# A change to a kernel

A Trainium2 kernel in raw Bass. Each change is traced through the code before it is run; then its result is given, and at the end why.

## The inputs

From the reference program:

~~~python
D_MODEL = 1024
BATCH = 1
SEQ = 2048
DEPTH = 2
N_A_LAYERS = DEPTH // 2
N_B_LAYERS = DEPTH - N_A_LAYERS
CONV_WIDTH = 3
N_HEADS = 8
HEAD_DIM = 64
ATT_WIDTH = N_HEADS * HEAD_DIM
Q_BLOCK = 128
RMS_EPS = 1e-6
DEPTH_2 = 1
D_MIX = 1024
POOL_WINDOWS = (2, 4, 8, 16)
POOL_WIDTH = 512
POOL_GROUP = POOL_WIDTH // len(POOL_WINDOWS)
N_KV_HEADS = 2
ATTN_WIDTH = N_HEADS * HEAD_DIM
KV_WIDTH = N_KV_HEADS * HEAD_DIM
N_IDX_HEADS = 8
IDX_DIM = 64
TOPK_MAX = 256
ROPE_THETA = 10000.0
EPS = 1e-6
SPLITS = (POOL_WIDTH, POOL_WIDTH, ATTN_WIDTH, KV_WIDTH, KV_WIDTH, ATTN_WIDTH,
          N_IDX_HEADS * IDX_DIM, IDX_DIM, N_IDX_HEADS)
D_IN_PROJ = 2888
_drawn_inputs = setup_inputs
def setup_inputs(seed=0):
    out = dict(first_inputs(seed))
    for name, value in second_inputs(seed + 1).items():
        if name != "x":
            out[name + "_2"] = value
    return out
def setup_inputs(seed=0):
    import zlib
    import numpy as np
    out = dict(_drawn_inputs(seed))
    spreads = {}
    factors = {'norm_kv': 6.591, 'norm_b': 6.823, 'b_ada_2': 5.373, 'q_norm_w_2': 8.0, 'k_norm_w_2': 8.0}
    for name, (base, spread) in spreads.items():
        noise = np.random.default_rng([zlib.crc32(name.encode()), seed]).standard_normal(out[name].shape)
        drawn = base * np.exp(spread * noise) if base else spread * noise
        out[name] = __import__('jax').numpy.asarray(drawn.astype(out[name].dtype))
    for name, factor in factors.items():
        out[name] = (out[name] * factor).astype(out[name].dtype)
    return out
~~~

## The kernel

This version passes the check below. Parts that the changes do not touch are left out, as marked.

~~~python
import math
import concourse.bass as bass
import numpy as np
from concourse import mybir
from collections import namedtuple
from contextlib import ExitStack, contextmanager
F32 = mybir.dt.float32
F32R = mybir.dt.float32r
ALU = mybir.AluOpType
ACT = mybir.ActivationFunctionType
P = 128
SEQ, DM = 2048, 1024
TILES = SEQ // P
KC = DM // P
NT = SEQ // 512
# ... lines 16 to 19 left out
    def sb(self, name, shape, dt=F32):
        return self.ctx.enter_context(self.nc.sbuf_tensor("s_" + name, shape, dt, side=self.side))
    def ps(self, name, shape, dt=F32):
# ... lines 23 to 26 left out
PART = HALF_SEQ // 2
# ... lines 28 to 50 left out
    for slot, of in ((M.A11_B11, one[0]), (M.A21, two[0]), (M.A22_T4, two[1]), (M.A12_B21, one[1])):
        eng.dma_start(raw[:, slot], of).then_inc(landed, 16)
def phase_mixer(nc, sem, x, norm_a, w_in_a, conv_a, w_out_a, ident, xt_hi, xt_lo, early_raw, late_raw, x_late, y_t, y_out, space, landed, split, next_product, acc, pt, rows):
# ... lines 54 to 57 left out
    PAIRS = TILES // 4
# ... lines 59 to 63 left out
    with ExitStack() as ctx:
        al = Alloc(nc, ctx)
# ... lines 66 to 83 left out
        first = al.sb("mx_first", [P, PART])
# ... lines 85 to 93 left out
        ps = [*(of[:].rearrange("p (a n) -> p a n", a=2) for of in acc), *(of[:].rearrange("p a k n -> p a (k n)") for of in pt)]
        x_in = [sem(f"nx_x_in{j}") for j in range(2)]
        norm_in, ready = sem("nx_norm_in"), sem("nx_ready")
        squared, rooted, inverted, normed = sem("nx_squared"), sem("nx_rooted"), sem("nx_inverted"), sem("nx_normed")
# ... lines 98 to 103 left out
        cw_in, summed, hi_done, lo_done, product = sem("mx_cw_in"), sem("mx_summed"), sem("mx_hi_done"), sem("mx_lo_done"), sem("mx_product")
# ... lines 105 to 314 left out
        def _(dve):
            def norm(i):
# ... lines 317 to 354 left out
            def add_up(g, n):
# ... lines 356 to 359 left out
                if n == 1:
                    dve.wait_ge(summed, 4 * g + 1)
# ... lines 362 to 364 left out
                if n == 3:
                    dve.wait_ge(summed, 4 * g + 2)
                    ins = nc.vector.tensor_tensor(w[:, M.S4_B22], w[:, M.A12_B21], w[:, M.S2_T2], ALU.subtract)
                ins.then_inc(summed, 1)
# ... lines 369 to 380 left out
            def combine(g, m):
# ... lines 382 to 385 left out
                if m == M.S2_T2:
                    dve.wait_ge(first_kept, g + 1)
                    nc.vector.tensor_tensor(u2[:], b, first[:], ALU.add).then_inc(u2_made, 1)
# ... lines 389 to 391 left out
                if m == M.A12_B21:
                    nc.vector.tensor_tensor(upper[:, 0:PART], b, first[:], ALU.add).then_inc(c11_left, 1)
# ... lines 394 to 587 left out
    def at(name, offset, slot, shape, dt=F32):
# ... lines 589 to 591 left out
def make_factors(nc, dve, slot, done, before, b12):
# ... lines 593 to 595 left out
    dve.wait_ge(done, before + 2)
    nc.vector.tensor_tensor(slot(M.S2_T2), slot(M.S4_B22), slot(M.S1_T1), ALU.subtract).then_inc(done, 1)
    dve.wait_ge(done, before + 3)
    nc.vector.tensor_tensor(slot(M.A22_T4), slot(M.S2_T2), slot(M.A12_B21), ALU.subtract).then_inc(done, 1)
class ProjectSpace:
    MOD = 3 * DM // 2
    STEPS = 2 * KC
    AHEAD_BLOCKS = ((slice(0, 3), slice(3, KH)), (slice(0, KH),))
    def __init__(self, nc, sem, at_hi):
        KB = 1024
        S, UNIT = 8 * KB, P // 2
        hi, lo, rest = (at_hi + n * MULTS * S for n in range(3))
        block = [P, KH, PART]
        def at(name, offset, shape, dt=F32):
# ... lines 610 to 614 left out
        self.first, self.u2 = (at(of, hi + 3 * S + (4 + 2 * n) * KB, [P, PART]) for n, of in enumerate(("first", "u2")))
# ... lines 616 to 627 left out
        self.scale, self.c_col, self.ones, self.oa_small = small[:, 0:2 * KC], small[:, 2 * KC:3 * KC], small[:, 3 * KC:3 * KC + 1], small[:, 3 * KC + 1:]
        self.w_in, self.norms_in = [sem(f"pb_w_in{j}") for j in range(2)], sem("pb_norms_in")
        self.scaled, self.summed, self.w_hi_done, self.w_lo_done = sem("pb_scaled"), sem("pb_summed"), sem("pb_w_hi"), sem("pb_w_lo")
# ... lines 631 to 645 left out
    def scale_weights(self, nc, act, g, half):
        M = Strassen
        act.wait_ge(self.w_in[g % 2], 64 * (g // 2 + 1))
        act.wait_ge(self.norms_in, 32)
        first, last = ((M.A11_B11, M.A21), (M.A12_B21, M.A22_T4))[half]
# ... lines 651 to 654 left out
    def add_up(self, nc, dve, g, n):
# ... lines 656 to 660 left out
        if n == 1:
            dve.wait_ge(self.summed, 4 * g + 1)
# ... lines 663 to 665 left out
        if n == 3:
            dve.wait_ge(self.summed, 4 * g + 2)
            ins = nc.vector.tensor_tensor(w[:, M.S4_B22], w[:, M.A12_B21], w[:, M.S2_T2], ALU.subtract)
        ins.then_inc(self.summed, 1)
    def split_hi(self, nc, act, g, m):
        act.wait_ge(self.summed, 4 * (g + 1))
# ... lines 672 to 715 left out
def out_a_programs(nc, sem, x, y_t, y_stored, ident, space, landed, split, product, acc, pt, x1, h_late, proj, weights, norms, c_in, w_ada, b_ada, mod_kept):
# ... lines 717 to 720 left out
    PAIRS = TILES // 2
# ... lines 722 to 727 left out
    added, squared, rooted = sem("oa_added"), sem("oa_squared"), sem("oa_rooted")
# ... lines 729 to 737 left out
    def sync(sp):
# ... lines 739 to 750 left out
        for n in range(TILES):
# ... lines 752 to 764 left out
            if n == 9:
# ... lines 766 to 769 left out
                with nc.allow_non_contiguous_dma(reason="a norm's weight, once"):
                    for which, norm in enumerate(norms):
                        sp.dma_start(proj.scale[:, which * KC:which * KC + KC], norm.rearrange("(k p) -> p k", p=P)).then_inc(proj.norms_in, 16)
# ... lines 773 to 777 left out
    def gpsimd(pool):
        nc.gpsimd.memset(eps, EPS).then_inc(ready, 1)
        nc.gpsimd.memset(proj.ones, 1.0).then_inc(proj.mod_ready, 1)
# ... lines 781 to 783 left out
    def scalar(act):
# ... lines 785 to 792 left out
        def stats(n):
# ... lines 794 to 798 left out
            nc.scalar.activation(xn[:, j], xin[:, j], ACT.Square, accum_out=ss[:, j:j + 1]).then_inc(squared, 1)
            act.wait_ge(squared, n + 1)
            nc.scalar.activation(root[:, j:j + 1], ss[:, j:j + 1], ACT.Sqrt, bias=eps, scale=1.0 / DM).then_inc(rooted, 1)
# ... lines 802 to 844 left out
    def vector(dve):
# ... lines 846 to 854 left out
        def norm(n):
            j = n % DEEP
            dve.wait_ge(rooted, n + 1)
# ... lines 858 to 926 left out
def project_programs(nc, sem, proj, acc, pt, weights, h_late, out_t, mod_kept, mod_row, next_space):
# ... lines 928 to 938 left out
    first, u2, u3, upper, lower, mod, ones, MOD = proj.first, proj.u2, proj.u3, proj.upper, proj.lower, proj.mod, proj.ones, proj.MOD
    u4 = upper[:, PART:]
    sums, turned = ([of[:].rearrange(f"{dims} -> p a ({inner})", a=2) for of in banks] for banks, dims, inner in ((acc, "p (a n)", "n"), (pt, "p a k n", "k n")))
    ps = [sums[0], turned[0], sums[1], turned[1]]
    PAIRS = TILES // 4
# ... lines 944 to 948 left out
    opened, upper_out, lower_out = sem("pb_opened"), next_space.upper_out, next_space.lower_out
# ... lines 950 to 953 left out
    def sync(sp):
# ... lines 955 to 964 left out
        def store_upper(g):
# ... lines 966 to 970 left out
            sp.dma_start(out_v[2 * STORED_AT[p], h], upper[:]).then_inc(upper_out, 16)
# ... lines 972 to 978 left out
        for g in range(GROUPS):
# ... lines 980 to 987 left out
            if g == 2:
                for j in range(2):
                    sp.wait_ge(proj.late_out[j], 16 * (PAIRS - 1))
# ... lines 991 to 1006 left out
        next_space.load_first(sp, out_t, (upper_out, 16 * END), product, MULTS * END)
        store_upper(END)
        sp.wait_ge(mod_out, 16)
        sp.wait_ge(product, MULTS * END + MULTS)
        next_space.load_values(sp, out_t, 0)
# ... lines 1012 to 1017 stand in the diff
        def late_split(m):
            act.wait_ge(product, MULTS * LAST + m + 1)
            if m >= AHEAD:
                act.wait_ge(late_in[m], 16)
# ... lines 1022 to 1027 left out
        def keep_first(g):
# ... lines 1029 to 1031 left out
            nc.scalar.activation(first[:], bank_of(ps, g, M.A11_B11), ACT.Copy).then_inc(first_kept, 1)
# ... lines 1033 to 1066 left out
    def vector(dve):
# ... lines 1068 to 1075 left out
        def combine(g, m):
# ... lines 1077 to 1080 left out
            if m == M.S2_T2:
                dve.wait_ge(first_kept, g + 1)
                nc.vector.tensor_tensor(u2[:], b, first[:], ALU.add).then_inc(u2_made, 1)
            if m == M.S1_T1:
                dve.wait_ge(u2_made, g + 1)
                if g:
                    dve.wait_ge(upper_out, 16 * g)
                nc.vector.tensor_tensor(u4, b, u2[:], ALU.add).then_inc(u4_made, 1)
            if m == M.A12_B21:
                nc.vector.tensor_tensor(upper[:, 0:PART], b, first[:], ALU.add).then_inc(c11_left, 1)
# ... lines 1091 to 1131 left out
    def tensor(pe):
# ... lines 1133 to 1142 left out
        pe.wait_ge(proj.taken, 3 * TILES // 4 + 6 * PAIRS)
# ... lines 1144 to 1179 left out
class SecondOutSpace:
    AC = 4
    DEEP = 4
    EARLY = 2
    def __init__(self, nc, sem, right):
        at, KB, AC, D = nc.alloc_sbuf_tensor_at, 1024, self.AC, self.DEEP
# ... lines 1186 to 1189 left out
        base = nc.sbuf_base + 2 * KC * SEQ * 4
# ... lines 1191 to 1195 left out
        self.norms, self.norms_s = (at("s_pr_" + of, [P, 2], F32, offset=base + 44 * KB + 256 + n * 32) for n, of in enumerate(("norms", "norms_s")))
# ... lines 1197 to 1204 left out
        self.cols_in, self.norms_in, self.scale_made = sem("ob_cols_in"), sem("pr_norms_in"), sem("ob_scale_made")
# ... lines 1206 to 1229 left out
HD = 64
HEADS = 8
CHUNK = 512
class FirstHeads:
    def __init__(self, nc, sem, base):
# ... lines 1235 to 1245 left out
        self.upper_out, self.lower_out = sem("pb_upper_out"), sem("pb_lower_out")
# ... lines 1247 to 1249 left out
    def load_first(self, sp, kvqg_t, stored, product, before):
# ... lines 1251 to 1253 left out
        sp.wait_ge(product, before + M.S2_T2 + 1)
# ... lines 1255 to 1262 left out
    def split_first_high(self, nc, act, product, before):
        act.wait_ge(product, before)
# ... lines 1265 to 1276 left out
def phase_stick(nc, sem, kvqg_t, o_t, ident, loaded, space, w_out_b, x1, mod_row, norm_w, head_norms):
    SCALE = HD ** -0.5
    PAIRS = HEADS // 2
    PIECE = CHUNK
    PIECES = SEQ // PIECE
    DEEP = 3
    units = [(pair, qb, at, n) for pair in range(PAIRS) for qb in range(TILES) for at, n in chunks_of(qb)]
    U = len(units)
    EACH = U // PAIRS
    weights_at = [EACH + n for n in (12, 16, 20, 24)]
    outputs_at = [U - n for n in (7, 4)]
# ... lines 1288 to 1292 left out
    block_of, n_blocks, diagonals = {}, 0, {}
    for u in range(U):
        if opens(u):
            diagonals[u] = len(diagonals)
        block_of[u] = n_blocks
# ... lines 1298 to 1304 stand in the diff
    turns, turn_of = [], {}
    for t in range(-2, U + 2):
        if 0 <= t < U:
            for s in range(2):
                turn_of["unit", t, s] = len(turns)
# ... lines 1310 to 1313 left out
    with ExitStack() as ctx:
        al = Alloc(nc, ctx)
# ... lines 1316 to 1346 left out
        def _(sp):
            def load(pair, piece):
                n, cols = pair * PIECES + piece, piece_cols(piece)
                sp.wait_ge(kl_done, n - PIECES + 1)
                sp.dma_start(k_raw[:, cols], rows[0, pair][:, cols]).then_inc(k_in[piece], 16)
                sp.wait_ge(ql_done, n - PIECES + 1)
                sp.dma_start(q_raw[:, cols], rows[2, pair][:, cols]).then_inc(q_in[piece], 16)
                sp.wait_ge(stepped, n - PIECES + 1)
# ... lines 1355 to 1367 left out
            with nc.allow_non_contiguous_dma(reason="a few values of each channel, once"):
                for n, of in enumerate((mod_row[DM:2 * DM], norm_w, mod_row[0:DM])):
                    sp.dma_start(space.cols[:, n], of.rearrange("(k p) -> p k", p=P)).then_inc(space.cols_in, 16)
                for n, of in enumerate(head_norms):
                    w = of.rearrange("(p a) -> p a", a=1)
                    for at in range(0, P, 32):
                        half = at % HD
                        sp.dma_start(space.norms[at:at + 32, n:n + 1], w[half:half + 32]).then_inc(space.norms_in, 16)
                        sp.dma_start(space.norms_s[at:at + 32, n:n + 1], w[half ^ 32:(half ^ 32) + 32]).then_inc(space.norms_in, 16)
            for pair in range(PAIRS):
# ... lines 1378 to 1381 left out
                if pair == PAIRS - 1:
                    sp.wait_ge(kl_done, PAIRS * PIECES)
                    sp.wait_ge(ql_done, PAIRS * PIECES)
                    sp.wait_ge(o_out[0], 16 * PAIRS)
# ... lines 1386 to 1406 left out
        def _(act):
            def split(n, pair, piece):
                j, cols = pair % 2, piece_cols(piece)
                if n == 0:
                    return
                if pair >= 2:
                    act.wait_ge(z_ready, 2 * EACH * (pair - 1))
                act.wait_ge(k_in[piece], 16 * (pair + 1))
                nc.scalar.activation(k_hi[:, j, cols], k_raw[:, cols], ACT.Copy).then_inc(kh_done, 1)
                act.wait_ge(q_in[piece], 16 * (pair + 1))
                nc.scalar.activation(q_hi[:, j, cols], q_raw[:, cols], ACT.Copy).then_inc(qh_done, 1)
# ... lines 1418 to 1423 left out
            def leave(u, s):
                n = units[u][3]
                act.wait_ge(turned, 2 * u + s + 1)
                if u == 0:
                    act.wait_ge(loaded.upper_out, 16 * TILES)
# ... lines 1429 to 1460 left out
        def _(dve):
            dve.wait_ge(edge_set, 1)
            def split(n, pair, piece):
                j, cols = pair % 2, piece_cols(piece)
                if n:
                    dve.wait_ge(kh_done, n + 1)
                    nc.vector.tensor_tensor(loaded.k_lo_of(pair)[:, cols], k_raw[:, cols], k_hi[:, j, cols].bitcast(F32), ALU.subtract).then_inc(kl_done, 1)
                    dve.wait_ge(qh_done, n + 1)
                    nc.vector.tensor_tensor(q_lo[:, j, cols], q_raw[:, cols], q_hi[:, j, cols].bitcast(F32), ALU.subtract).then_inc(ql_done, 1)
                dve.wait_ge(v_in[piece], 16 * (pair + 1))
                if pair:
                    dve.wait_ge(v_turned, n - PIECES + 1)
                nc.vector.tensor_tensor(v_step[:, cols], v_raw[:, j, cols], v_raw[:, j, 1 + cols.start:1 + cols.stop],
                                        ALU.subtract).then_inc(stepped, 1)
# ... lines 1475 to 1525 left out
        def _(pe):
# ... lines 1527 to 1563 left out
            def weigh(u):
                pair, qb, at, n = units[u]
                o = o_ps[block_of[u] % 2]
                pe.wait_ge(p_ready, 2 * u + 2)
                pe.wait_ge(v_left, pair * PIECES + qb * P // PIECE + 1)
                if opens(u) and block_of[u] >= 2:
                    pe.wait_ge(o_left, block_of[u] - 1)
                for c in range(0, n, P):
                    for s in range(2):
                        rows_s = slice(s * HD, s * HD + HD)
                        ins = nc.tensor.matmul(o[rows_s, 0:P], v_nat[:, pair % 2, (at + c) // P, rows_s], prob[:, u % DEEP, s, c:c + P],
                                               start=opens(u) and c == 0, stop=closes(u) and c + P == n)
                ins.then_inc(weighed, 1)
            for t in range(-2, U + 2):
                if 0 <= t + 2 < U:
                    scores(t + 2)
# ... lines 1580 to 1589 stand in the diff
    BY_DVE, BY_ACT = (0, 1, 2), (4, 5, 6, 7, 3)
    BESIDE = len(BY_ACT) - 1
    with ExitStack() as ctx:
        al = Alloc(nc, ctx)
# ... lines 1594 to 1603 left out
        product, added, weighted, squared = sem("ob_product"), sem("ob_added"), sem("ob_weighted"), sem("ob_squared")
# ... lines 1605 to 1648 left out
        def _(act):
# ... lines 1650 to 1654 left out
            def squares(t):
# ... lines 1656 to 1659 left out
                nc.scalar.activation(junk[:], space.x_of(t), ACT.Square, accum_out=ss[:, j, 0:1]).then_inc(squared, 1)
                act.wait_ge(squared, 2 * t + 1)
                nc.scalar.activation(root[:, j, 0:1], ss[:, j, 0:1], ACT.Sqrt, bias=eps, scale=1.0 / DM).then_inc(rooted1, 1)
                act.wait_ge(weighted, t + 1)
                nc.scalar.activation(junk[:], y[:, j], ACT.Square, accum_out=ss[:, j, 1:2]).then_inc(squared, 1)
# ... lines 1665 to 1695 left out
        def _(dve):
# ... lines 1697 to 1705 left out
            def first_inverse(t):
# ... lines 1707 to 1710 left out
                dve.wait_ge(squared, 2 * t + 2)
# ... lines 1712 to 1748 left out
        def _(pe):
# ... lines 1750 to 1776 left out
            for i in range(STEPS):
                if i < TILES:
                    multiply(i)
                if 0 <= i - TILES < NT - 1:
# ... lines 1781 to 1785 left out
HALO = max(WINDOWS)
# ... lines 1787 to 1789 left out
ROW_U, ROW_GP, ROW_Q, ROW_K, ROW_V, ROW_GA, ROW_QI, ROW_KI, ROW_WI = (int(r) for r in np.cumsum([0, 512, 512, 512, 128, 128, 512, 512, 64]))
# ... lines 1791 to 1795 left out
class AttentionSpace:
    def __init__(self, nc, sem):
        self.nc, self.sem = nc, sem
    def before_rotation(self, right):
        KB = 1024
        self.k_first = right.sb("sa_k_first", [P, 2, KV_HEADS, P], F32R)
        self.w_mix = self.nc.alloc_sbuf_tensor_at("s_pr_w_mix", [P, len(WINDOWS), P], F32, offset=self.nc.sbuf_top)
        self.pad = right.sb("sa_pad", [P, 32])
        self.ki_qi_q = right.sb("sa_ki_qi_q", [P, 4, SEQ], F32R)
        base = self.nc.sbuf_top
        self.ki_hi, self.ki_lo = self.ki_qi_q[:, 0], self.ki_qi_q[:, 1]
# ... lines 1807 to 1812 stand in the diff
        self.ki_in = [self.sem(f"sa_ki_in{n}") for n in range(len(KEY_PIECES["index"]))]
        self.q_in, self.qi_in = ([self.sem(f"sa_{of}_in{j}") for j in range(2)] for of in ("q", "qi"))
        self.rows_out, self.rows_stored = [self.sem(f"pr_out{j}") for j in range(2)], [0, 0]
        self.last_rows_out = self.sem("pr_last_out")
        self.wi_in, self.k_first_in = self.sem("sa_wi_in"), self.sem("sa_k_first_in")
    def before_selection(self, left):
        KB, at = 1024, self.nc.alloc_sbuf_tensor_at
# ... lines 1820 to 1823 left out
        self.out_w += [at(f"s_oc_w_arg{n}", [P, DM], F32R, offset=from_arg + (8 * n + 4) * KB) for n in range(6)]
        from_k, self.k_hi = place("sa_k_hi", [P, KV_HEADS, SEQ], F32R)
        self.k_lo = left.sb("sa_k_lo", [P, KV_HEADS, SEQ], F32R)
        self.out_w += [at(f"s_oc_w_k{n}", [P, DM], F32R, offset=from_k + (8 * n + 4) * KB) for n in range(4)]
        self.out_w_hi, self.out_w_lo = self.out_w[0:KC], self.out_w[KC:]
        of_low = [from_arg + (8 * n + 4) * KB for n in range(2, 6)] + [from_k + (8 * n + 4) * KB for n in range(4)]
# ... lines 1830 to 1832 left out
        self.out_m, self.out_g = (at(f"s_oc_{of}_raw", [P, 2, KC, P], F32, offset=from_score + (n + 1) * 8 * KB) for n, of in enumerate("mg"))
# ... lines 1834 to 1845 left out
def load_queries(sp, to, landed, b, first, rot_hi, rot_lo):
    for half, of in enumerate((rot_hi, rot_lo)):
        rows = of[first:first + 512, :].rearrange("(h d) (t n) -> t d h n", d=HD, n=P)
        sp.dma_start(to[half * HD:half * HD + HD, b % 2].bitcast(F32), rows[ORDER[b]]).then_inc(landed[b % 2], 16)
def load_keys(sp, space, kind, piece, rot_hi, rot_lo):
    cols = slice(*KEY_PIECES[kind][piece])
    of = [(ROT_KI, space.ki_hi, space.ki_lo)] if kind == "index" else [(ROT_K + HD * g, space.k_hi[:, g], space.k_lo[:, g]) for g in range(KV_HEADS)]
    landed = (space.ki_in if kind == "index" else space.k_in)[piece]
    for row, hi, lo in of:
        for half in range(2):
            rows = slice(half * HD, half * HD + HD)
            sp.dma_start(hi[rows, cols].bitcast(F32), rot_hi[row:row + HD, cols]).then_inc(landed, 16)
            sp.dma_start(lo[rows, cols].bitcast(F32), rot_lo[row:row + HD, cols]).then_inc(landed, 16)
def phase_project_rotate(nc, sem, w_in, xt_hi, xt_lo, w_pool, pool_scale, cos_t, sin_t, inv_count, p_t, mix_t, rot_hi, rot_lo, space, first, first_ps):
# ... lines 1860 to 1862 left out
    order = []
# ... lines 1864 to 1872 left out
    B = len(order)
    assert order[B - 1][0] == order[B - 2][0] == "plain" and order[B - 1][1] in gates
    posts = {b: n for n, b in enumerate(b for b in range(B) if order[b][0] != "plain")}
    norms_of = {b: n for n, b in enumerate(b for b in range(B) if order[b][0] == "norm")}
    pools_of = {b: n for n, b in enumerate(b for b in range(B) if order[b][0] == "pool")}
    turned_rows = {b: (HD if order[b][1] == ROW_KI else P) for b in posts if b not in pools_of}
    loads_of, at = {}, 0
    for b in turned_rows:
        at += turned_rows[b] // 32
        loads_of[b] = at
    def outputs(b):
        kind, first, cols, g = order[b]
        if kind == "pool":
            return [(stage[:, b % 2], mix_t[g * P:g * P + P, :])]
        if kind == "plain":
            return [(stage[:, b % 2], p_t[first:first + P, :])]
        to = {True: ROT_Q + first - ROW_Q, first >= ROW_K: ROT_K + first - ROW_K, first >= ROW_QI: ROT_QI + first - ROW_QI}[True]
        rows = turned_rows[b]
        rest = [(stage[rows:cols, b % 2], p_t[first + rows:first + cols, :])] if rows < cols else []
        return rest + [(rot[0:rows].bitcast(F32), rot_hi[to:to + rows, :]), (stage[0:rows, b % 2], rot_lo[to:to + rows, :])]
    outs_of, stored = {}, space.rows_stored
    turned_blocks = {b: n for n, b in enumerate(turned_rows)}
    with ExitStack() as ctx:
        al = Alloc(nc, ctx)
        raw, w_hi, w_lo = first.next_raw, first.next_hi, [first.next_lo, al.sb("pr_w_lo1", [P, KC, P], F32R)]
        stage = al.sb("pr_stage", [P, 2, SEQ])
        cos, sin, work, wide, w_mix = space.cos, space.sin, space.work, space.wide, space.w_mix
        rot = al.sb("pr_rot", [P, SEQ], F32R)
        al.sb("pr_kept", [P, (first.next_end - nc.sbuf_base) // 4])
        scale = al.sb("pr_scale", [P, WIDTHS])
# ... lines 1903 to 1914 stand in the diff
        for b in range(B - 1):
            stored[b % 2] += len(outputs(b))
            outs_of[b] = stored[b % 2]
        N_CONST = 16 * 5
        block = ctx.enter_context(nc.Block())
        def q_scale(b):
            return -HD ** -0.5 if order[b][1] < ROW_K else 1.0
        def wide_free(eng, b):
            before = [c for c in range(b) if c in norms_of or c in pools_of]
            if before and before[-1] in norms_of:
# ... lines 1925 to 1930 stand in the diff
                _, first, cols, _ = order[b]
                sp.wait_ge(lo_done, b)
                sp.dma_start(raw[:, :, 0:cols], w_in[:, first:first + cols].rearrange("(k p) n -> p k n", p=P)).then_inc(w_loaded, 16)
            def load_swapped(b):
# ... lines 1935 to 1937 left out
                for to in range(0, turned_rows[b], 32):
                    sp.dma_start(work[to:to + 32, :, 0:HALF],
                                 stage[to ^ 32:(to ^ 32) + 32, b % 2].rearrange("p (c n) -> p c n", c=2)).then_inc(xs_in, 16)
            load(1)
            sp.dma_start(cos[:], cos_t).then_inc(const_in, 16)
# ... lines 1943 to 1948 left out
            for b in range(B):
                if b and b + 2 < B:
                    load(b + 2)
                if b in turned_rows:
                    load_swapped(b)
            last_turned = max(turned_rows)
            sp.wait_ge(posted, posts[last_turned] + 1)
            sp.wait_ge(mixed, WIDTHS)
            for b in range(last_turned - 1, last_turned + 1):
                sp.wait_ge(out_done[b % 2], 16 * outs_of[b])
# ... lines 1959 to 1963 left out
            for g in range(KV_HEADS):
                for half in range(2):
                    for n, of in enumerate((rot_hi, rot_lo)):
                        sp.dma_start(space.k_first[half * HD:half * HD + HD, n, g].bitcast(F32), of[ROT_K + HD * g:ROT_K + HD * g + HD, 0:P]).then_inc(space.k_first_in, 16)
            load_queries(sp, space.qi_two, space.qi_in, FIRST_SELECTING + 1, ROT_QI, rot_hi, rot_lo)
            load_queries(sp, space.q_two, space.q_in, 1, ROT_Q, rot_hi, rot_lo)
            (src, dst), = outputs(B - 1)
            sp.wait_ge(left, B - 1 + NT)
            sp.dma_start(dst, src).then_inc(space.last_rows_out, 16)
# ... lines 1973 to 1982 stand in the diff
                elif b in posts:
                    pool.wait_ge(rot_lo_done, turned_blocks[b] + 1)
                pool.wait_ge(left, b + 1)
                for src, dst in outputs(b):
                    nc.gpsimd.dma_start(dst, src).then_inc(out_done[b % 2], 16)
        @block.scalar
        def _(act):
            nc.scalar.preload_act_table(ACT.Sqrt)
            def split(b):
                cols = order[b][2]
                act.wait_ge(w_loaded, 16 * (b + 1))
                if b >= 2:
                    act.wait_ge(product, b - 1)
                nc.scalar.activation(w_hi[b % 2][:, :, 0:cols], raw[:, :, 0:cols], ACT.Copy).then_inc(hi_done, 1)
            def leave(b):
                cols = order[b][2]
                act.wait_ge(product, b + 1)
                if b >= 2:
                    act.wait_ge(out_done[b % 2], 16 * outs_of[b - 2])
                gate = order[b][1] in gates
                nc.scalar.activation(stage[0:cols, b % 2], ps[b % 2][0:cols], ACT.Silu if gate else ACT.Copy).then_inc(left, 1)
                if b in norms_of:
# ... lines 2005 to 2010 stand in the diff
                    nc.scalar.activation(wide[:], ps[b % 2][:], ACT.Sqrt, bias=eps[:], scale=1.0 / HD).then_inc(rooted, 1)
                if b in pools_of:
                    g = order[b][3]
                    act.wait_ge(const_in, N_CONST)
                    act.wait_ge(mixed, pools_of[b] + 1)
                    nc.scalar.activation(stage[:, b % 2], ps[b % 2][:], ACT.Copy, scale=scale[:, g:g + 1]).then_inc(blended, 1)
# ... lines 2017 to 2027 stand in the diff
                if b:
                    leave(b - 1)
                if b + 1 < B:
                    split(b + 1)
                if b:
                    behind(b - 1)
            if B - 2 in turned_rows:
                take_high(B - 2)
            act.wait_ge(out_done[(B - 1) % 2], 16 * outs_of[B - 3])
            for t in range(NT):
                act.wait_ge(product, B + t)
                cols = slice(t * 512, t * 512 + 512)
                nc.scalar.activation(stage[:, (B - 1) % 2, cols], ps[(B - 1) % 2][:, cols], ACT.Silu).then_inc(left, 1)
        @block.vector
        def _(dve):
# ... lines 2043 to 2047 left out
            def split(b):
                cols = order[b][2]
                dve.wait_ge(hi_done, b + 1)
                nc.vector.tensor_tensor(w_lo[b % 2][:, :, 0:cols], raw[:, :, 0:cols], w_hi[b % 2][:, :, 0:cols].bitcast(F32), ALU.subtract).then_inc(lo_done, 1)
            def rotate(b):
                kind, _, _, norm = order[b]
                rows = turned_rows[b]
                def halves(t):
                    return t.rearrange("p (c n) -> p c n", c=2)
                a, s, r = halves(stage[0:rows, b % 2]), work[0:rows, :, 0:HALF], halves(wide[0:rows])
                c_v, s_v = halves(cos[0:rows]), halves(sin[0:rows])
                dve.wait_ge(left, b + 1)
                dve.wait_ge(xs_in, 16 * loads_of[b])
                if kind == "turn":
                    nc.vector.tensor_tensor(s, s, s_v, ALU.mult).then_inc(done, 1)
                    nc.vector.tensor_tensor(a, a, c_v, ALU.mult).then_inc(done, 1)
                    count[0] += 2
# ... lines 2065 to 2081 stand in the diff
                u = stage[:, b % 2]
                dve.wait_ge(left, b + 1)
                dve.wait_ge(posted, posts[b])
                wide_free(dve, b)
                for c in range(2):
# ... lines 2087 to 2099 left out
                    first = 0
                    if c == 0:
                        first = HALO
                        then(nc.vector.tensor_tensor(wide[:, 0:HALO], work[:, now, HALO:2 * HALO], inv[:, g], ALU.mult))
                        then(nc.vector.tensor_tensor(wide[:, 0:HALO], wide[:, 0:HALO], u[:, 0:HALO], ALU.subtract))
                    ins = nc.vector.scalar_tensor_tensor(wide[:, at + first:at + HALF], work[:, now, HALO + first:], 1.0 / w, u[:, at + first:at + HALF],
# ... lines 2106 to 2109 left out
                        ins.then_inc(posted, 1)
            def take_low(b):
                rows, n = turned_rows[b], turned_blocks[b]
                low = stage[0:rows, b % 2]
# ... lines 2114 to 2125 stand in the diff
                    rotate(b - 1)
# ... lines 2127 to 2135 stand in the diff
                for t in range(NT):
                    ins = nc.tensor.matmul(ps[b % 2][:, t * 512:t * 512 + 512], w_mix[:, order[b][3], :], wide[:, t * 512:t * 512 + 512], start=True, stop=True)
                ins.then_inc(mixed, 1)
            for b in range(B):
                cols = order[b][2]
# ... lines 2141 to 2143 left out
                if b - 2 in norms_of:
                    pe.wait_ge(rooted, norms_of[b - 2] + 1)
                if b - 2 in pools_of:
                    pe.wait_ge(blended, pools_of[b - 2] + 1)
                if b == B - 1:
                    for t in range(NT):
# ... lines 2150 to 2153 left out
                        ins.then_inc(product, 1)
                    break
                for k in range(KC):
                    if k == KC - 1 and b - 1 in pools_of:
# ... lines 2158 to 2164 stand in the diff
                            ins = nc.tensor.matmul(ps[b % 2][0:cols, t * 512:(t + 1) * 512], w[b % 2][:, k, 0:cols], a[:, k, t * 512:(t + 1) * 512],
                                                   start=(k == 0 and m == 0), stop=(k == KC - 1 and m == 2))
                ins.then_inc(product, 1)
def normal_point(share):
# ... lines 2169 to 2173 left out
def phase_select_attend(nc, sem, p_t, rot_hi, rot_lo, bit_int, bit_val, half_powers, rank_row, inverse_t, mix_t, ident, space, w_out):
    GROUP, WIDE = 512, 1024
    FAR = 1e30
    LOWEST = -3e38
# ... lines 2178 to 2188 left out
    PAIRS = HEADS // 2
    SLOTS = TILES * PAIRS
    CHUNKS = SEQ // GROUP
    P_DEEP, R_DEEP, DEEP, BANKS = 3, 3, 3, 5
# ... lines 2193 to 2240 left out
        b, pair = divmod(s, PAIRS)
# ... lines 2242 to 2244 left out
        qb, pair = divmod(s, PAIRS)
# ... lines 2246 to 2255 left out
    U = len(units)
# ... lines 2257 to 2297 left out
    with ExitStack() as ctx:
        al = Alloc(nc, ctx)
# ... lines 2300 to 2359 left out
        summed = al.sb("sa_summed", [1, 1])
# ... lines 2361 to 2367 left out
        sampled, meant, squared, sd_ready, guessed = sem("sa_sampled"), sem("sa_meant"), sem("sa_squared"), sem("sa_sd_ready"), sem("sa_guessed")
        moved_on = sem("sa_moved_on")
        counted, moved, signed, turned_up = sem("sa_counted"), sem("sa_moved"), sem("sa_signed"), sem("sa_turned_up")
# ... lines 2371 to 2382 left out
        def _(sp):
# ... lines 2384 to 2391 left out
            def bring_inverse(qb):
# ... lines 2393 to 2398 left out
                for side in range(2):
                    sp.dma_start(spread[side * HD:side * HD + HD], inverse_t.rearrange("(c s) q -> s c q", s=2)[side].partition_broadcast(HD)).then_inc(spread_in, 16)
# ... lines 2401 to 2404 left out
            def load_weights(k):
                sp.wait_ge(turned, 2 * unit_of[PAIRS * 12 - 1, len(parts(11)) - 1] + 2)
# ... lines 2407 to 2431 left out
        def _(pool):
# ... lines 2433 to 2465 left out
            def start_search(b):
                i, j = place_of(b), b % 2
                pool.wait_ge(squared, i + 1)
# ... lines 2469 to 2517 left out
            def find_rank(b):
# ... lines 2519 to 2529 left out
                nc.gpsimd.tensor_copy(reported[:], summed[:]).then_inc(selected, 1)
# ... lines 2531 to 2563 left out
        def _(act):
# ... lines 2565 to 2587 left out
            def leave_outputs(qb):
                act.wait_ge(weighed, unit_of[PAIRS * (qb + 1) - 1, len(parts(qb)) - 1] + 1)
# ... lines 2590 to 2598 left out
            def square(b):
# ... lines 2600 to 2603 left out
                nc.scalar.activation(junk_a[:, 0:n], score[:, b % AHEAD, 0:n], ACT.Square, bias=minus_mean[:], accum_out=squares[:]).then_inc(squared, 1)
                act.wait_ge(squared, i + 1)
# ... lines 2606 to 2640 left out
            nc.scalar.activation(w_idx[:], turn[turn_of["weights",] % 2][:, 0:TILES * IDX_HEADS].rearrange("p (t h) -> p t h", h=IDX_HEADS), ACT.Copy,
                                 scale=HD ** -0.5 * IDX_HEADS ** -0.5 * SMALL).then_inc(wi_left, 1)
# ... lines 2643 to 2682 left out
        def _(dve):
# ... lines 2684 to 2694 left out
            def mask(qb, h, m):
# ... lines 2696 to 2706 left out
                before = -LOWEST
                if m:
                    dve.wait_ge(masked, masks[qb, h, m - 1] + 1)
                    before = low_top[:, s % DEEP, side, m - 1:m]
                nc.vector.tensor_tensor_reduce(out=arg[:, s % DEEP, side, at:at + w], in0=pr[p % BANKS][:, 0:w], in1=bias[:, qb % 2, at:at + w], scale=1.0,
                                               scalar=before, op0=ALU.add, op1=ALU.min, accum_out=low_top[:, s % DEEP, side, m:m + 1]).then_inc(masked, 1)
# ... lines 2713 to 2776 left out
            def search(qb):
# ... lines 2778 to 2787 left out
                before = done[0]
                with dve.Fori(0, BITS) as i:
                    nc.vector.tensor_scalar(cand[:], pref[:], bit_i[:, bass.ds(i, 1)], flip[:, 0:1], ALU.bitwise_or, ALU.bitwise_xor).then_inc(searched, 1)
                    dve.wait_ge(searched, i * 4 + (before + 1))
                    nc.vector.tensor_scalar(ge, s, cand[:].bitcast(F32), None, ALU.is_ge, ALU.add, accum_out=tally[:, 0:1]).then_inc(searched, 1)
                    dve.wait_ge(searched, i * 4 + (before + 2))
                    nc.vector.tensor_scalar(kept[:], tally[:, 0:1], float(TOP), bit_f[:, bass.ds(i, 1)], ALU.is_ge, ALU.mult).then_inc(searched, 1)
                    dve.wait_ge(searched, i * 4 + (before + 3))
                    nc.vector.tensor_tensor(pref[:], pref[:], kept[:], ALU.bitwise_or).then_inc(searched, 1)
                    dve.wait_ge(searched, i * 4 + (before + 4))
# ... lines 2798 to 2891 left out
        def _(pe):
# ... lines 2893 to 2905 left out
            def scores(kind, qb, h, m):
# ... lines 2907 to 2918 left out
                if n >= BANKS:
                    was, b, head, part = products[n - BANKS]
# ... lines 2921 to 2952 left out
            def weigh(u):
                s, g = units[u]
                qb, pair = divmod(s, PAIRS)
                at, w = groups_of(s)[g]
                kv = pair // (PAIRS // KV_HEADS)
                if pair == 0 and g == 0 and qb:
                    pe.wait_ge(o_left, qb)
                pe.wait_ge(v_left, at // GROUP + 1)
                pe.wait_ge(p_ready, 2 * u + 2)
                for c in range(0, w, P):
                    for side in range(2):
                        ins = nc.tensor.matmul(o_ps[side * HD:side * HD + HD, pair * P:pair * P + P], v_nat[:, (at + c) // P, kv * HD:kv * HD + HD],
                                               prob[:, u % P_DEEP, side, c:c + P], start=at + c == 0, stop=at + c + P == keys(qb))
                ins.then_inc(weighed, 1)
# ... lines 2967 to 2983 left out
def phase_out_2(nc, sem, space, xf, first_r, mix_t, p_t, inverse_t, gate_row, out):
# ... lines 2985 to 2990 left out
    with ExitStack() as ctx:
        al = Alloc(nc, ctx)
# ... lines 2993 to 3065 left out
        def _(dve):
            def split(t):
                j = t % DEEP
                dve.wait_ge(m_in[j], 48 * (t // DEEP))
                nc.vector.tensor_tensor(m_raw[:, j], m_raw[:, j], g_raw[:, j], ALU.mult).then_inc(gated, 1)
                dve.wait_ge(gated, t + 1)
                dve.wait_ge(m_hi_done, t + 1)
                nc.vector.tensor_tensor(lo_of[t % SPLIT], m_raw[:, j], hi_of[t % SPLIT].bitcast(F32), ALU.subtract).then_inc(m_lo_done, 1)
# ... lines 3074 to 3120 left out
def program(nc, a):
# ... lines 3122 to 3133 left out
        def sem(name):
            taken.append(nc.alloc_semaphore(name=name))
            return taken[-1]
# ... lines 3137 to 3140 left out
        al = Alloc(nc, ctx)
        return al.sb(name + "_hi", [P, KC, SEQ], F32R), al.sb(name + "_lo", [P, KC, SEQ], F32R)
    with ExitStack() as ctx, semaphores() as seam:
        ident = Alloc(nc, ctx).sb("ident", [P, P])
        first_heads = FirstHeads(nc, seam, nc.sbuf_base)
        with ExitStack() as first, semaphores() as sem:
# ... lines 3147 to 3154 left out
            split, product = [sem("oa_y_hi"), sem("oa_y_lo")], sem("oa_product")
# ... lines 3156 to 3185 left out
def shape_constants():
# ... lines 3187 to 3189 left out
    cos, sin = np.cos(angle), np.sin(angle)
# ... lines 3191 to 3206 left out
~~~

## The check

Each version is built for the chip and then run in the instruction-level simulator with its race detector on. The run must end, and the outputs must be finite and agree with the reference within bounds. A version can fail by a data race, a semaphore race, a deadlock, NaN or inf, wrong values, a read of memory that it has not written, or a refusal by the build. The simulator fills memory that was never written with NaN and refuses most reads of bytes that still belong to an earlier tile. The race detector takes semaphore waits and drains, with what follows from them, as order. Queue order serves between TensorE's matmuls and transposes, except in the row-tile case below; on another engine it does not order a compute instruction's write after an earlier compute instruction's read, whatever the distance. It also counts as data races, when nothing orders them, two engines on one PSUM bank and 32-partition quadrant, reads included; two matmuls from different row tiles of one tiling mode into one bank and quadrant; and two Pool instructions in which different Q7 cores both read or both write the same 16 partitions, the cores being counted from each operand's start partition. A wait on an engine's compute instruction covers its earlier compute instructions. Most reads of SBUF or PSUM bytes last written under another tensor's name are refused, padding included.

## Change 1, to the kernel above

~~~diff
--- before.py
+++ after.py
@@ -1012,6 +1012,7 @@
         next_space.load_values(sp, out_t, 1)
         store_lower(END)
     def gpsimd(pool):
+        pool.wait_ge(upper_out, 16)
         for b in range(2):
             store_unit(pool, proj, h_late, PAIRS - 1, b, proj.last_out[b])
     def scalar(act):
@@ -1298,7 +1299,7 @@
         n_blocks += closes(u)
     def chore_step(pair, piece):
         return pair * EACH + (-8, -5, 4, 12)[piece]
-    chores = [(max(chore_step(pair, piece), -2 + piece), pair, piece) for pair in range(PAIRS) for piece in range(PIECES)]
+    chores = [(max(chore_step(pair, piece), 2 * piece - 2), pair, piece) for pair in range(PAIRS) for piece in range(PIECES)]
     assert [c[0] for c in chores] == sorted(c[0] for c in chores)
     def chores_at(t):
         return [(n, pair, piece) for n, (at, pair, piece) in enumerate(chores) if at == t]
@@ -1580,10 +1581,10 @@
                 if 0 <= t < U:
                     for s in range(2):
                         transpose(t, s)
+                if 0 <= t - 1 < U:
+                    weigh(t - 1)
                 for c in chores_at(t - 1):
                     transpose_v(*c)
-                if 0 <= t - 1 < U:
-                    weigh(t - 1)
 def phase_out_b(nc, sem, space, x1, o_t, kvqg_t, norm_f, ident, xf, first_r, xt_hi, xt_lo, xt_raw, next_w, next_ps):
     AC, D, EARLY = space.AC, space.DEEP, space.EARLY
     PIECE_TILES = 4
@@ -1807,6 +1808,7 @@
         self.qi_two, self.q_two = (self.ki_qi_q[:, n].rearrange("p (j h n) -> p j h n", j=2, n=P) for n in (2, 3))
         self.cos, self.sin, self.wide = (self.nc.alloc_sbuf_tensor_at("s_pr_" + of, [P, SEQ], F32, offset=base + n * 8 * KB)
                                          for n, of in enumerate(("cos", "sin", "wide")))
+        self.wide_lo = self.nc.alloc_sbuf_tensor_at("s_pr_wide_lo", [P, SEQ], F32R, offset=base + 16 * KB)
         self.work = self.nc.alloc_sbuf_tensor_at("s_pr_work", [P, 2, HALO + SEQ // 2], F32, offset=base + 24 * KB)
         self.wi_raw = [self.nc.alloc_sbuf_tensor_at(f"s_sa_wi_raw{j}", [IDX_HEADS, SEQ // 2], F32, offset=base + n * KB) for j, n in enumerate((4, 12))]
         self.out_w = [self.nc.alloc_sbuf_tensor_at(f"s_oc_w_ki{n}", [P, DM], F32R, offset=base + n * 4 * KB) for n in range(6)]
@@ -1903,12 +1905,13 @@
         inv = al.sb("pr_inv", [P, WIDTHS, HALO])
         norms, norms_s = first.norms, first.norms_s
         eps = al.sb("pr_eps", [P, 1])
-        ones = al.sb("pr_ones", [P, P])
+        ones = al.sb("pr_ones", [P, P], F32R)
+        ones_f = wide[:, 0:P]
         ps = [first_ps, al.ps("pr_ps1", [P, SEQ])]
         w_loaded, hi_done, lo_done = first.next_in, first.next_hi_done, first.next_lo_done
         product, left = sem("pr_product"), sem("pr_left")
         const_in, ones_ready, done, xs_in = sem("pr_const_in"), sem("pr_ones_ready"), sem("pr_chain"), sem("pr_xs_in")
-        squared, summed, rooted = sem("pr_squared"), sem("pr_summed"), sem("pr_rooted")
+        squared, squares_hi, squares_lo, summed, rooted = (sem("pr_" + of) for of in ("squared", "squares_hi", "squares_lo", "summed", "rooted"))
         posted, mixed, blended = sem("pr_posted"), sem("pr_mixed"), sem("pr_blended")
         out_done = space.rows_out
         rot_hi_done, rot_lo_done = sem("pr_rot_hi"), sem("pr_rot_lo")
@@ -1925,6 +1928,10 @@
                 eng.wait_ge(posted, posts[before[-1]] + 1)
             elif before:
                 eng.wait_ge(mixed, pools_of[before[-1]] + 1)
+        def rot_free(eng, b):
+            if turned_blocks[b]:
+                before = list(turned_rows)[turned_blocks[b] - 1]
+                eng.wait_ge(out_done[before % 2], 16 * outs_of[before])
         @block.sync
         def _(sp):
             def load(b):
@@ -1973,10 +1980,10 @@
         @block.gpsimd
         def _(pool):
             nc.gpsimd.memset(eps[:], EPS).then_inc(ones_ready, 1)
-            nc.gpsimd.memset(ones[:], 0.0).then_inc(ones_ready, 1)
+            nc.gpsimd.memset(ones_f, 0.0).then_inc(ones_ready, 1)
             pool.wait_ge(ones_ready, 2)
             for h in range(2):
-                nc.gpsimd.memset(ones[h * HD:h * HD + HD, h * HD:h * HD + HD], 1.0).then_inc(ones_ready, 1)
+                nc.gpsimd.memset(ones_f[h * HD:h * HD + HD, h * HD:h * HD + HD], 1.0).then_inc(ones_ready, 1)
             for b in range(B - 1):
                 if b in pools_of:
                     pool.wait_ge(blended, pools_of[b] + 1)
@@ -2005,6 +2012,10 @@
                     wide_free(act, b)
                     act.wait_ge(left, b + 1)
                     nc.scalar.activation(wide[:], stage[:, b % 2], ACT.Square).then_inc(squared, 1)
+                    act.wait_ge(squared, norms_of[b] + 1)
+                    act.wait_ge(ones_ready, 5)
+                    rot_free(act, b)
+                    nc.scalar.activation(rot[:], wide[:], ACT.Copy).then_inc(squares_hi, 1)
             def behind(b):
                 if b in norms_of:
                     act.wait_ge(summed, norms_of[b] + 1)
@@ -2017,11 +2028,10 @@
             def take_high(b):
                 rows, n = turned_rows[b], turned_blocks[b]
                 act.wait_ge(posted, posts[b] + 1)
-                if n:
-                    before = list(turned_rows)[n - 1]
-                    act.wait_ge(out_done[before % 2], 16 * outs_of[before])
+                rot_free(act, b)
                 nc.scalar.activation(rot[0:rows], stage[0:rows, b % 2], ACT.Copy, scale=q_scale(b)).then_inc(rot_hi_done, 1)
             act.wait_ge(ones_ready, 4)
+            nc.scalar.activation(ones[:], ones_f, ACT.Copy).then_inc(ones_ready, 1)
             for b in range(B):
                 if b - 2 in turned_rows:
                     take_high(b - 2)
@@ -2065,17 +2075,23 @@
                     dve.wait_ge(done, count[0])
                     nc.vector.tensor_tensor(a, a, s, ALU.add).then_inc(posted, 1)
                     return
-                dve.wait_ge(first.norms_in, 16 * 16)
-                dve.wait_ge(squared, norms_of[b] + 1)
                 for c in range(2):
                     nc.vector.scalar_tensor_tensor(s[:, c], s[:, c], norms_s[:, norm:norm + 1], s_v[:, c], ALU.mult, ALU.mult).then_inc(done, 1)
-                    nc.vector.scalar_tensor_tensor(a[:, c], a[:, c], norms[:, norm:norm + 1], c_v[:, c], ALU.mult, ALU.mult).then_inc(done, 1)
                 dve.wait_ge(rooted, norms_of[b] + 1)
                 nc.vector.reciprocal(wide[:], wide[:]).then_inc(done, 1)
                 count[0] += 5
                 dve.wait_ge(done, count[0])
                 then(nc.vector.tensor_tensor(a, a, s, ALU.add))
                 nc.vector.tensor_tensor(a, a, r, ALU.mult).then_inc(posted, 1)
+            def turn_own(b):
+                norm = order[b][3]
+                a, c_v = (t.rearrange("p (c n) -> p c n", c=2) for t in (stage[:, b % 2], cos[:]))
+                dve.wait_ge(first.norms_in, 16 * 16)
+                dve.wait_ge(squared, norms_of[b] + 1)
+                for c in range(2):
+                    nc.vector.scalar_tensor_tensor(a[:, c], a[:, c], norms[:, norm:norm + 1], c_v[:, c], ALU.mult, ALU.mult).then_inc(done, 1)
+                dve.wait_ge(squares_hi, norms_of[b] + 1)
+                nc.vector.tensor_tensor(space.wide_lo[:], wide[:], rot[:].bitcast(F32), ALU.subtract).then_inc(squares_lo, 1)
             def pool(b):
                 g = order[b][3]
                 w = WINDOWS[g]
@@ -2114,12 +2130,14 @@
                 dve.wait_ge(rot_hi_done, n + 1)
                 nc.vector.scalar_tensor_tensor(low.bitcast(F32R), low, q_scale(b), rot[0:rows].bitcast(F32), ALU.mult, ALU.subtract).then_inc(rot_lo_done, 1)
             for b in range(B + 1):
-                if b + 1 < B:
-                    split(b + 1)
                 if b == 1:
                     dve.wait_ge(const_in, N_CONST)
                 if b - 2 in turned_rows:
                     take_low(b - 2)
+                if b - 1 in norms_of:
+                    turn_own(b - 1)
+                if b + 1 < B:
+                    split(b + 1)
                 if b - 1 in pools_of:
                     pool(b - 1)
                 elif b - 1 in posts:
@@ -2127,9 +2145,10 @@
         @block.tensor
         def _(pe):
             def sum_squares(b):
-                pe.wait_ge(squared, norms_of[b] + 1)
-                for t in range(NT):
-                    ins = nc.tensor.matmul(ps[b % 2][:, t * 512:t * 512 + 512], ones[:], wide[:, t * 512:t * 512 + 512], start=True, stop=True)
+                pe.wait_ge(squares_lo, norms_of[b] + 1)
+                for part, of in enumerate((rot, space.wide_lo)):
+                    for t in range(NT):
+                        ins = nc.tensor.matmul(ps[b % 2][:, t * 512:t * 512 + 512], ones[:], of[:, t * 512:t * 512 + 512], start=part == 0, stop=part == 1)
                 ins.then_inc(summed, 1)
             def pool_mix(b):
                 pe.wait_ge(posted, posts[b] + 1)
@@ -2158,7 +2177,7 @@
                         pool_mix(b - 1)
                     if k == KC // 2 and b - 1 in norms_of:
                         if b == 1:
-                            pe.wait_ge(ones_ready, 4)
+                            pe.wait_ge(ones_ready, 5)
                         sum_squares(b - 1)
                     for m, (w, a) in enumerate(split_pass_list(w_hi, w_lo, xt_hi, xt_lo)):
                         for t in range(NT - 1 if b == 0 else 0, NT):
~~~

### Trace

1. Hunks in order.
 - `gpsimd` of the projection: `pool.wait_ge(upper_out, 16)` added ahead of `store_unit`.
 - `chores`: the lower bound becomes `2 * piece - 2`.
 - Stick phase PE loop: `weigh(t - 1)` moves ahead of `transpose_v` of `chores_at(t - 1)`.
 - `space.wide_lo`, F32R, [P, SEQ], at `base + 16 * KB`.
 - `ones` becomes F32R, `ones_f = wide[:, 0:P]`; semaphores `squares_hi`, `squares_lo`.
 - `rot_free` helper; Pool memsets now fill `ones_f`.
 - ACT `leave`: a copy of `wide` to `rot`; `take_high` uses `rot_free`; ACT copies `ones_f` to `ones` (`ones_ready` 5).
 - DVE: `rotate` loses the two `a` products and two waits; `turn_own` gets them, plus the subtraction into `wide_lo`; the loop order becomes take_low, turn_own, split, then pool/rotate.
 - PE `sum_squares`: eight matmuls over `rot` and `wide_lo`, behind `squares_lo`; the wait ahead of its first call becomes `ones_ready` 5.

2. Added Pool wait. `upper_out` rises by 16 in `store_upper(g)` on SP, so its first store satisfies the wait. Could SP need Pool's stores before that store? SP's printed wait at `g == 2` is on `proj.late_out`, whereas Pool increments `proj.last_out`. Where `last_out` is awaited is left out. Nothing printed closes a cycle.

3. Chores. EACH = 4*(1+2+3+4) = 40. Pair 0 steps were max(-8,-2), max(-5,-1), 4, 12 = -2, -1, 4, 12; now -2, 0, 4, 12. Pair 1 is 32, 35, 44, 52, unchanged. The list stays sorted, so the assert holds. Only piece 1 of pair 0 moves. Its first user is unit 4 (qb 4): `scores(4)` is issued at t = 2, `weigh(4)` at t = 5. The piece is split at t = 0 and transposed at t = 1. It arrives in time.

4. `weigh` before `transpose_v`. At t = 1, `weigh(0)` needs `v_left` >= 1; chore 0 (at -2) was transposed at t = -1. Piece 2 is transposed at t = 5 and first weighed as unit 12 at t = 13; piece 3 at t = 13, first weighed as unit 24 at t = 25. No `weigh` needs the transpose that now follows it. `p_ready` needs the exits of unit t-1, whose transposes precede. The full order of exits on ACT and DVE is left out; `weigh` does not itself take a turn slot, so the printed turn numbering still matches PE's order.

5. `wide_lo` against `wide`. `wide` is at `base + n * 8 * KB` with n = 2, so both names cover the same 8 KiB. DVE reads `wide` (last written by ACT's Square under `wide`) and writes `wide_lo` at the same addresses with the same unit step. PE then reads it under `wide_lo`. ACT's later Sqrt rewrites all of `wide` before `reciprocal` reads it. PE's read waits `squares_lo`; Sqrt waits `summed`. The names and order close. In-place subtraction with two tensor inputs has no 2-port mode by the Trainium skill's VectorE page, so no half-split overlap arises.

6. `ones`. The memsets take `ones_ready` to 4, ACT waits 4, copies to F32R, and reaches 5. PE waits 5 ahead of its first use. Could Square overwrite `wide` while that copy still reads it? ACT waits `left, b + 1` first, and those increments come from ACT instructions after the copy, so the wait covers it. Pool's DVE writes to `wide` likewise wait on `left`. Closed.

7. `rot`. In ACT iteration b, `take_high(b-2)` writes `rot`, then `leave(b-1)`, if a norm, waits through `rot_free` for the outputs of the preceding turned block. Those outputs come after `rot_lo_done`, so `take_low`'s read is covered too. Later `take_high(b-1)` waits `posted`, which follows `rooted`, which follows `summed`; PE's and DVE's reads of the squares are covered.

8. Does that wait deadlock? ACT's `leave(b-1)`, for a norm after the first, needs DVE's `take_low(b-3)`, which is in DVE iteration b-1. With the old DVE order, `split(b)` would stand ahead of it and need ACT's `split(b)`, but that precedes `leave(b-1)`. The new order puts `take_low` first, then `turn_own(b-1)`, which needs `squared` and `squares_hi` from the same `leave`, then `split(b+1)`. PE's `sum_squares(b-1)` sits within block b, whose weights were split one iteration earlier. No cycle closes.

9. Arithmetic of `done`: `turn_own` adds 2, `rotate` adds 2 for `s` and 1 for the reciprocal, total 5, matching `count[0] += 5`. The sum of squares is ones times high plus ones times low with `start` on part 0 and `stop` on part 1, each slice one 512-column bank. Values are consistent.

10. The moved `a` products. They overwrite `stage[:, b % 2]` in place. Who else reads that stage slot? `load_swapped(b)` on SP issues DMAs with source `stage[to ^ 32:(to ^ 32) + 32, b % 2]` into `work`, incrementing `xs_in`. The swap must take the unmultiplied rows. The old code ran the `a` products after `dve.wait_ge(xs_in, 16 * loads_of[b])`. That wait remains in `rotate`, but `turn_own(b-1)` runs earlier in the DVE iteration, with `split(b+1)` between.

11. What does `turn_own` wait for? Only `first.norms_in` at 256 and `squared` at `norms_of[b] + 1`. `squared` comes from ACT's Square after `wide_free` and `left, b + 1`; neither involves this block's `xs_in`. This orders ACT's read of stage, not the DMA's.

12. Could some other chain carry `xs_in` of this block? Its only printed wait is in `rotate`. An earlier `rotate` awaits an earlier block's count. The `rot_free` and `out_done` waits concern earlier blocks. The wait between `turn_own`'s products and its subtraction is on `squares_hi`, after the stage write.
 SP's side: `load(b+2)` waits `lo_done` of an earlier split, then `load_swapped(b)` issues. The left-out lines at 1935 to 1937 can delay the issue of the DMA but cannot make its end precede DVE's write. Could they hold it until after the products? Even so it would then copy multiplied rows, and a printed cause for that is missing: `posted` for this block comes only after `rotate`, which itself needs the DMA.

13. Concrete trip: a norm block c. ACT finishes its stage copy, `left` reaches c + 1. SP sends four 32-row swaps reading `stage[:, c % 2]`; ACT runs Square and increments `squared`. DVE then multiplies `stage[:, c % 2]` by `norms` and `cos` over both halves. The DMA reads and the DVE writes touch the same bytes, all 128 partitions and 2048 columns, with no order. The DMA's completion semaphore is the order the Trainium skill's DMA page offers, and it is awaited only afterwards.

14. Weighing. The added names, `wide`/`wide_lo` alias, `rot` sharing and reordered loops all close as far as printed. The unordered stage write against the swap DMA's read occurs for every norm block on every schedule; wrong rotated values would only be its consequence where timing lets the write win. The forecast is a data race on `stage` between `turn_own` and `load_swapped`.

Verdict before the run: it fails with a data race (chance of passing: 4 in 100).

### Result

The version failed with a data race.

~~~text
RaceCondition: Single-core race (core 0)
WRITE(s_pr_stage) without proper synchronization with prior op READ(s_pr_stage) that updates pr_xs_in to 16, but this WRITE only waited on pr_xs_in >= 0 since its last clear or decrement (32 increments before that are not counted). The prior op is SDMA packets on HWDGE queue of SP (qSPDynamicHW) engines 0,1,2,3,4,5,6,7,8,9,10,11,12,13,14,15 (#535 on engine 0).
Prior Instruction I-21781 :  SP DMACopy wait:S[pr_left]>=1 out=[dt.float32@s_pr_work_21759_set:[[2080, 32], [1040, 2], [1, 1024]]] in=[dt.float32@s_pr_stage_set+131072:[[4096, 32], [1024, 2], [1, 1024]]] queue=qSPDynamicHW mode=Copy oob_is_err=True cce_op=AluOpType.bypass single_packet=False ant_dge_precooked=False  update:S[pr_xs_in]+=16
Current Instruction I-22215 : DVE TensorScalarPtr wait:S[pr_squared]>=1 out=[dt.float32@s_pr_stage_set:[[4096, 128], [1, 1024]]] in=[dt.float32@s_pr_stage_set:[[4096, 128], [1, 1024]], dt.float32@s_pr_norms_11333_set:[[2, 128], [1, 1]], dt.float32@s_pr_cos_21755_set:[[2048, 128], [1, 1024]]] op0=AluOpType.mult reverse0=False op1=AluOpType.mult reverse1=False apply_transpose=False is_tensor_scalar_addr=False is_scalar_tensor_tensor=True is_tensor_tensor_scan=False negate_second_output=False  update:S[pr_chain]++1
~~~

## Trying a fix

Step 13 found this fault: the SP copy into `work` is its swap DMA, and the DVE write to `s_pr_stage` is the first product in `turn_own`. It waits on `pr_squared` only, with `pr_xs_in` at 0. It needs `xs_in` at `16 * loads_of[b]` there.

~~~diff
--- before.py
+++ after.py
@@ -2089,4 +2089,5 @@
                 dve.wait_ge(first.norms_in, 16 * 16)
                 dve.wait_ge(squared, norms_of[b] + 1)
+                dve.wait_ge(xs_in, 16 * loads_of[b])
                 for c in range(2):
                     nc.vector.scalar_tensor_tensor(a[:, c], a[:, c], norms[:, norm:norm + 1], c_v[:, c], ALU.mult, ALU.mult).then_inc(done, 1)
~~~

The wait puts every swap read of a norm block ahead of both in-place products. The risk is a deadlock: `turn_own(c)` now needs SP past `load(c + 2)`, which needs `lo_done` at c + 2. That comes with `split(c + 1)`, one DVE iteration earlier, so no cycle shows. The left-out waits in `load_swapped` likely concern earlier blocks only. A fault hidden behind this race remains possible, but none shows, so a pass is likely. Chance of passing: 89 in 100.

The patched version passed the check.

The run confirms the missing `xs_in` wait and, for the check, that waiting on `xs_in` earlier closes no cycle; it was not run on a chip. On the product itself the message shows only the `pr_squared` wait; ahead of it `turn_own` also waits on `first.norms_in`, which does not cover the swap either. The forecast's guess that `load_swapped`'s left-out waits concern earlier blocks only was wrong: the message shows the first swap DMA waiting for `pr_left` at 1, which is the count of its own block, 0. ACT gives that count ahead of the Square for which `turn_own` already waits, so this wait adds no cycle; the rest of those lines is not printed. The patch cures the fault but also holds the `wide_lo` subtraction and the `split` that follows it on DVE behind the swap; with the subtraction ahead of this wait, the subtraction would not wait for the swap (not run).

## Why change 1 failed

A wait on one engine's read of a buffer does not by itself cover a DMA's read of it. `squared` marks the end of ACT's Square, which reads `stage` but is not ordered after the swap, so it says nothing about the DMA. Before the change both `a` products stood in `rotate`, below the `xs_in` wait.

The rule comes from the message and the Trainium skill's DMA page, by which data movement is known finished only at the full semaphore count. On a chip the swap could copy rows already multiplied, giving wrong rotated values, depending on timing (not run).

The trace in hindsight. Steps 10 to 13 decided it: they found the `a` products moved above the `xs_in` wait and ruled out other carriers. Step 2 rested on left-out lines for where `last_out` is awaited, step 3 for `chunks_of` and for when a piece is split, and step 4 for the exits and for the rest of the turn numbering; that `weigh` takes no turn slot is printed, since its matmuls write only `o_ps`. The pass of the patched version, which keeps those hunks, settles these for the check, along with the `wide`/`wide_lo` overlap, the `ones` copy and the reordered DVE loop; no run tested any of these alone. Step 9's count holds in the patched version too, since the added line is a wait and increments nothing.

To carry over. When a compute write moves earlier in its engine's program, list every reader of the bytes it overwrites, DMAs included, and check that each is still ordered ahead of it: a compute read by a wait or a drain, with what follows from them, and an SP DMA's read, as here, by a wait on its completion semaphore or through another wait that follows from that completion. A wait on another engine's read of the same buffer covers a DMA only if that read itself comes after the DMA's completion.
